# A change to a kernel

A Trainium2 kernel in raw Bass. Each change is traced through the code before it is run; then its result is given, and at the end why.

## The inputs

From the reference program:

~~~python
D_MODEL = 1024
BATCH = 1
SEQ = 256
DEPTH = 2
CHUNK = 64
Q_BLOCK = 128
N_A_LAYERS = DEPTH // 2
N_B_LAYERS = DEPTH - N_A_LAYERS
SSM_GROUP = 16
SSM_GROUPS = D_MODEL // SSM_GROUP
SSM_STATE = 64
DT_MIN = 0.001
DT_MAX = 0.1
N_HEADS = 16
QK_NOPE_DIM = 64
QK_ROPE_DIM = 32
V_HEAD_DIM = 64
Q_LORA_RANK = 256
KV_LORA_RANK = 256
ROPE_THETA = 10000.0
ATTN_SCALE = 1.0 / math.sqrt(QK_NOPE_DIM + QK_ROPE_DIM)
D_FF = ((8 * D_MODEL + 3 * 256 - 1) // (3 * 256)) * 256
EPS = 1e-6
HEAD_DIM = 64
MEM_LEN = 256
MEM_HEADS = 4
MEM_W = MEM_HEADS * HEAD_DIM
MIX_W = D_MODEL
BR_W = MIX_W - MEM_W
A_HEADS = BR_W // HEAD_DIM
B_HEADS = BR_W // (2 * HEAD_DIM)
LORA_W = 64
LORA_A = 64
N_A = DEPTH // 2
N_B = DEPTH - N_A
A_SHIFT = 3 * BR_W + LORA_W + LORA_A
A_IN = A_SHIFT + BR_W + 2 * MEM_W
B_IN = 2 * BR_W + 2 * MEM_W
NORM_EPS = 1e-6
LNX_EPS = 64e-5
_drawn_inputs = setup_inputs
def setup_inputs(seed=0):
    out = dict(first_inputs(seed))
    for name, value in second_inputs(seed + 1).items():
        if name != "x":
            out[name + "_2"] = value
    return out
def setup_inputs(seed=0):
    import zlib
    import numpy as np
    out = dict(_drawn_inputs(seed))
    spreads = {}
    factors = {'norm1_g': 7.839,
     'norm2_g': 2.709,
     's5_lam_re': 200.0,
     's5_b_glu': 8.0,
     'kv_ada_b': 3.423,
     'kv_norm_g': 8.0,
     'kv_a_norm_g': 8.0,
     'k_nope_norm_g': 8.0,
     'k_rope_norm_g': 8.0,
     'mla_q_norm_g': 8.0,
     'mla_q_nope_norm_g': 8.0,
     'mla_q_rope_norm_g': 8.0,
     'mem_norm_2': 8.0,
     'a_lnx_b_2': 22.008,
     'b_lam_k1_2': 25.53,
     'post_norm_2': 2.799,
     'a_w2_2': 8.0,
     'a_a0_2': 8.0,
     'a_a2_2': 3.308,
     'a_k_k_2': 8.0,
     'a_k_a_2': 8.0,
     'a_r_k_2': 2.908,
     'a_lnx_w_2': 8.0,
     'kv_norm_2': 8.0,
     'b_lam_q2_2': 2.921,
     'b_lam_k2_2': 32.109,
     'b_subln_2': 22.161}
    for name, (base, spread) in spreads.items():
        noise = np.random.default_rng([zlib.crc32(name.encode()), seed]).standard_normal(out[name].shape)
        drawn = base * np.exp(spread * noise) if base else spread * noise
        out[name] = __import__('jax').numpy.asarray(drawn.astype(out[name].dtype))
    for name, factor in factors.items():
        out[name] = (out[name] * factor).astype(out[name].dtype)
    return out
~~~

## The kernel

This version passes the check below. Parts that the changes do not touch are left out, as marked.

~~~python
from contextlib import ExitStack
import math
import numpy as np
import concourse.bass as bass
from concourse import mybir
F32 = mybir.dt.float32
I32 = mybir.dt.int32
ALU = mybir.AluOpType
ACT = mybir.ActivationFunctionType
AX_X = mybir.AxisListType.X
P = 128
T = 256
D = 1024
KC = D // P
# ... lines 15 to 35 left out
B_IN = 2 * BR + 2 * MW
HB = 6
LNX_EPS = 64e-5
CR = 64
NCR = T // CR
NU = NBR * NCR
LAM_INIT = 0.8 - 0.6 * math.exp(-0.3)
SLOTS = 6
LAG = 3
# ... lines 45 to 51 stand in the diff
ROUND = 1.5 * 2.0 ** 23
PI2_A = 6.28125
PI2_B = float((np.float32(TWO_PI - PI2_A).view(np.uint32) & np.uint32(0xFFFFF000)).view(np.float32))
PI2_C = float(np.float32(TWO_PI - PI2_A - PI2_B))
def alibi_slopes(n):
    def pow2(m):
        start = 2.0 ** (-8.0 / m)
        return [start ** (i + 1) for i in range(m)]
    if math.log2(n).is_integer():
        return pow2(n)
    c = 2 ** int(math.floor(math.log2(n)))
    return pow2(c) + pow2(2 * c)[0::2][: n - c]
def shape_constants():
# ... lines 65 to 67 left out
    parts["ones"] = np.ones((P, P))
# ... lines 69 to 103 left out
    for h, s in enumerate(np.array(alibi_slopes(HB), np.float32)):
# ... lines 105 to 108 left out
    at, cols = {}, 0
    for n, a in parts.items():
        at[n] = (cols, a.shape[1])
        cols += a.shape[1]
    return at, np.concatenate([np.asarray(a, np.float32) for a in parts.values()], axis=1)
CONST_AT, CONSTANTS = shape_constants()
# ... lines 115 to 118 left out
def vector_rows():
    tiles = [
        [("c", 8), ("ada_b", 96), ("kv_ada_b", 16)],
        [("norm1_g", 16), ("norm2_g", 16), ("s5_b_glu", 8), ("kv_norm_g", 8), ("kv_a_norm_g", 2),
# ... lines 123 to 129 left out
    for i, rows in enumerate(tiles):
# ... lines 131 to 136 left out
def blocks_kernel(nc, a, constants, out):
    ctx = ExitStack()
    with ctx:
# ... lines 140 to 145 left out
        c_act = sb("c_act", KC)
# ... lines 147 to 151 left out
        ring = sb("ring", RING * PANEL)
        aring = sb("aring", ARING * PANEL)
        acc = sb("acc", PANEL)
# ... lines 155 to 165 left out
        ada_landed = [done(f"ada_panel{i}_landed") for i in range(ARING + RING)]
# ... lines 167 to 178 left out
            def signals(self, name):
                made[name] = made.get(name, 0) + 1
                self.last = (done(name), made[name])
                return done(name), 1
# ... lines 183 to 203 left out
        def carve(base, n):
            return arena[:, base:base + n]
# ... lines 206 to 208 left out
        ident, ones, half = con("ident"), con("ones"), con("half")
        VEC_AT, VEC_N = vector_rows()
        VEC_LOADS = [sum(x[0] == i for x in VEC_AT.values()) for i in range(3)]
        def col(name, j):
            i, r, _ = VEC_AT[name]
            return vec[:, i * P + r + j:i * P + r + j + 1]
        def cols(name, j, k):
            i, r, _ = VEC_AT[name]
            return vec[:, i * P + r + j:i * P + r + j + k]
# ... lines 218 to 221 left out
        ADA_ORDER = [0, 1, 2, 3, 6, 4, 5]
# ... lines 223 to 227 left out
        ca_re, ca_im = [carve(i * CA_N, CA_N).rearrange("p (j k q) -> p j k q", k=L5, q=P5) for i in range(2)]
        xC_in = carve(0, 2048).rearrange("p (s n) -> p s n", s=L5)
        xC = carve(2048, 2048).rearrange("p (g s q) -> p g s q", s=L5, q=P5)
        o = 2 * 2048
        lam_rows = carve(o, 3 * P)[0:J5, :].rearrange("j (m n) -> j m n", n=P)
        group_rows = carve(o + 3 * P, 4 * P5)[0:G5, :].rearrange("g (m n) -> g m n", n=P5)
        group_rep = carve(o + 3 * P + 64, 4 * P)[0:G5, :].rearrange("g (m n) -> g m n", n=P)
        o += 7 * P + 64
        const5 = carve(o, CONST_HIDDEN - CONST_KEEP)
        o += CONST_HIDDEN - CONST_KEEP
        grp = carve(o, 4 * G5).rearrange("p (m g) -> p m g", g=G5)
        gmod = carve(o + 4 * G5, 2 * G5).rearrange("p (m g) -> p m g", g=G5)
        o += 6 * G5
        assert o <= 3 * 2048, o
        c_half = carve(3 * 2048, 2 * J5 * 2 * P5).rearrange("p (i j r q) -> p i j r q", i=2, r=2, q=P5)
        o = 2 * CA_N
        toep = carve(o, L5 * G5 * P5).rearrange("p (t n) -> p t n", t=L5)
        toep4 = carve(o, L5 * G5 * P5).rearrange("p (t g q) -> p t g q", t=L5, q=P5)
        row0 = toep[:, L5 - 1, 512:1024]
        o += L5 * G5 * P5
        raw = carve(o + 3 * 2048, 2048)
        aB = [carve(o + i * 2048, 2048).rearrange("p (i j n) -> p i j n", i=2, n=P) for i in range(2)]
        gC = carve(o, 2048).rearrange("p (h t n) -> p h t n", h=2, t=L5)
        wT = [x.rearrange("p (j i n) -> p j i n", i=2, n=P)
              for x in (carve(o + 2 * 2048, 2048), carve(o + 3 * 2048, 2048), carve(2048, 2048), carve(o + 2 * 2048, 2048))]
# ... lines 253 to 258 stand in the diff
        o += P
        bb = carve(o, 2 * J5 * P5).rearrange("p (i j q) -> p i j q", i=2, q=P5)
        o += 2 * J5 * P5
        powr = carve(o, 9 * J5).rearrange("p (k j) -> p k j", j=J5)
        o += 9 * J5
        ss = carve(o, 24).rearrange("p (m s) -> p m s", s=L5)
        o += 24
        assert o <= ARENA, o
        ct = acc[:, 0:1024].rearrange("p (i j q) -> p i j q", i=2, q=P5)
        bt = acc[:, 1024:2048].rearrange("p (i j q) -> p i j q", i=2, q=P5)
        small = stat[:, 0:21 * J5].rearrange("p (m j) -> p m j", j=J5)
        powi = stat[:, 21 * J5:30 * J5].rearrange("p (k j) -> p k j", j=J5)
        step4 = small[:, 0:4, :].rearrange("p (e i) j -> p e i j", e=2)
        row_late = rows[:, :]
        row_of = {0: row0, 1: row_late, 2: row_late}
        U = hT[:, :].rearrange("p (g c) -> p g c", c=C5)
        BU = sq[:, 2 * J5:].rearrange("p (c i j) -> p c i j", i=2, j=J5)
        kern = [x.rearrange("p (x n) -> p x n", n=P) for x in (sq[:, 0:512], carve(3 * 2048, 512))]
# ... lines 277 to 282 left out
        def ada_slot(i):
            if i < WIDE:
                return i % (ARING + RING), i // (ARING + RING) + 1
            slot = i % ARING
            earlier = sum(x % (ARING + RING) == slot for x in range(WIDE))
            return slot, earlier + (i - WIDE) // ARING + 1
# ... lines 289 to 291 left out
        def ada_picked(blk):
            return bank_of(("ada", blk)).rearrange("p (x y n) -> p y x n", y=4, n=32)[:, :, :, 0]
        def ada_taken(i):
            blk, k = i // KC, i % KC
            if i >= EARLY:
                return done("ada_used"), i - EARLY + 1
            if k == KC - 1:
                return filled_at(("row", blk))
            return done("early_used"), i - blk + 1
        class Carver:
            def __init__(self, base=0):
                self.o = base
            def __call__(self, n):
                self.o += n
                assert self.o <= ARENA, self.o
                return carve(self.o - n, n)
        NGU = FF // P
        NDN = NGU // 2
        hid = carve(ARENA - FF // P * T, FF // P * T).rearrange("p (n t) -> p n t", t=T)
        m1 = Carver(2 * (2 * T + 2 * MW))
        h2 = m1(KC * T).rearrange("p (k t) -> p k t", t=T)
        raw_h = carve(m1.o - KC * T, KC * (T + 1)).rearrange("p (k t) -> p k t", t=T + 1)
# ... lines 314 to 316 left out
        latent = [m1(2 * T).rearrange("p (k t) -> p k t", t=T) for _ in range(2)]
        latent_tok = [m1(2 * RKV).rearrange("p (b n) -> p b n", n=RKV) for _ in range(2)]
        krope_tok = m1(2 * DR).rearrange("p (b n) -> p b n", n=DR)
        k_tok1, q_tok1 = [m1(2 * H1 * DQK).rearrange("p (b h n) -> p b h n", b=2, n=DQK) for _ in range(2)]
# ... lines 321 to 340 left out
        mem_sq = acc[:, :].rearrange("p (k t) -> p k t", t=T)
        memn = [mem_sq, aring[:, 0:2 * D].rearrange("p (k t) -> p k t", t=T)]
        k_mem = [e2(2 * T).rearrange("p (m t) -> p m t", t=T) for _ in range(2)]
        v_mem = [e2(2 * MW).rearrange("p (b n) -> p b n", n=MW) for _ in range(2)]
# ... lines 345 to 365 left out
        k7, a7, v7, cum7, grow7, sig7, kk7, tmp7 = [tokens(r7(NB)) for _ in range(8)]
        lt7, x7, y7 = [units(r7(NB)) for _ in range(3)]
        lrb7, lak7 = [units(aring[:, i * NB:(i + 1) * NB]) for i in range(2)]
        v_tok = units(hT[:, 0:NB])
        k_tok = units(acc[:, 0:NB])
# ... lines 371 to 387 left out
        kT, qT = [tokens(f2(NB)) for _ in range(2)]
# ... lines 389 to 414 left out
        def memory(l):
# ... lines 416 to 418 left out
            def key(u):
                r, c, _ = head(u)
# ... lines 421 to 479 left out
        places += [carve(HEADS_AT + i * PANEL, PANEL) for i in range(RING)]
        order = list(range(2 * RING))
        uses = [[] for _ in places]
        place, turn, before = [], [], []
        for i, (_, _, key) in enumerate(weights):
# ... lines 485 to 497 left out
        ada_source = [kv_ada_w[k] if b == 6 else ada_w[b // 3][k, :, b % 3 * PANEL:(b % 3 + 1) * PANEL]
# ... lines 499 to 501 left out
        def _(eng):
            pe = Program("tensor")
            def mm(dst, w, x, first=True, last=True):
                return eng.matmul(dst, w, x, start=first, stop=last)
# ... lines 506 to 524 left out
            def coefficient_columns(m):
                rr = slice(2 * J5 * m, 2 * J5 * (m + 1))
                for h in range(2):
                    eng.wait_ge(*next_bank(("raw", m, h), "b"))
                    ps = bank_of(("raw", m, h)).rearrange("p (q x) -> p q x", x=2 * J5)
                    for q in range(P5 // 2):
# ... lines 531 to 534 left out
                        else:
                            for r in range(2):
                                src = raw[rr, (r * P5 + at) * N5:(r * P5 + at + 1) * N5]
                                last = mm(ps[r * N5:(r + 1) * N5, q, :], src, ident[rr, rr])
                    last.then_inc(*fills(("raw", m, h)))
            def keep_warm(n, pool="a"):
                b = POOLS[pool][turns[pool] % len(POOLS[pool])]
                eng.wait_ge(emptied[b], bank_uses[b])
                for _ in range(n):
                    mm(psum[:, b, 0:T], ones, const_sb[:, 0:T])
# ... lines 545 to 548 left out
            def ada_panels(first, n):
                for i in range(first, first + n):
                    blk, k = i // KC, i % KC
                    slot, _ = ada_slot(i)
                    if i == 0:
                        eng.wait_ge(done("c_act_ready"), 1)
                    eng.wait_ge(*ada_here(i))
                    if k == 0:
                        eng.wait_ge(*next_bank(("row", blk), "ada"))
                    ps = bank_of(("row", blk))
                    for x in range(4):
                        last = mm(ps[32 * x:32 * x + 32, :], c_act[:, k:k + 1].to_broadcast([P, 32]),
                                  early_slots[slot][:, x * 512:(x + 1) * 512], k == 0, k == KC - 1)
                    last.then_inc(*(fills(("row", blk)) if k == KC - 1 else pe.signals("early_used")))
            def row_columns(blk, row, pool):
                eng.wait_ge(*emptied_at(("row", blk)))
                eng.wait_ge(*next_bank(("ada", blk), pool))
                ps = bank_of(("ada", blk)).rearrange("p (x n) -> p x n", n=P)
                for x in range(4):
                    last = eng.transpose(ps[:, x, :], row[:, x * P:(x + 1) * P], ident)
                last.then_inc(*fills(("ada", blk)))
            def ada_rows(blk, pool="a"):
# ... lines 571 to 578 stand in the diff
                for h in range(2):
                    eng.wait_ge(*next_bank(("w", b, i, h), "s"))
                    ps = bank_of(("w", b, i, h)).rearrange("p (j n) -> p j n", n=P)
                    for j in range(4):
                        last = eng.transpose(ps[:, j, :], aB[b % 2][:, i, 4 * h + j, :], ident)
                    last.then_inc(*fills(("w", b, i, h)))
            def kernel_rows(b):
                if b == 0:
# ... lines 587 to 625 left out
            ada_panels(0, 2)
# ... lines 627 to 635 left out
            ada_panels(2, 1)
# ... lines 637 to 643 left out
            ada_panels(3, 1)
# ... lines 645 to 650 left out
            ada_panels(4, 1)
# ... lines 652 to 659 left out
            ada_panels(5, 1)
            inputs(1, 1)
            kernel_rows(1)
            ada_panels(6, 2)
            row_columns(0, row_of[0], "s")
# ... lines 665 to 669 left out
            ada_panels(8, 1)
            inputs(2, 1)
            kernel_rows(2)
            ada_panels(9, 3)
# ... lines 674 to 676 left out
            ada_panels(12, 1)
# ... lines 678 to 682 left out
            ada_panels(13, 1)
            vector_columns(1, "s")
            vector_columns(2, "s")
            ada_panels(14, 2)
            row_columns(1, row_of[1], "s")
            def y5_at(kh, r, k4, x):
                return bank_of(("y5", kh, r))[32 * k4:32 * k4 + 32, x * P:(x + 1) * P]
            def own_inputs(kh, r):
                eng.wait_ge(*next_bank(("y5", kh, r), "b"))
                for x in range(4):
                    for k4 in range(4):
# ... lines 694 to 708 stand in the diff
                kh = b // 2
                for x in range(4):
                    for i, c in enumerate((ca_re, ca_im)):
                        for k4 in (2 * (b % 2), 2 * (b % 2) + 1):
                            for r in range(2):
                                j, n5 = 16 * kh + 4 * k4 + x, slice(r * N5, (r + 1) * N5)
                                last = eng.matmul(y5_at(kh, r, k4, x), st[n5, :, i, j], c[n5, j, :, :], start=False,
                                                  stop=i == 1, skip_group_check=True)
# ... lines 717 to 739 left out
            state_outputs(2)
            for i in range(2):
                eng.wait_ge(*emptied_at(("gt", i)))
            for i in range(2):
                eng.wait_ge(*glu_w[i][1])
                eng.wait_ge(*next_bank(("glu", i), "b"))
                glu_part(i, glu_w[i][0], range(4))
            state_outputs(3)
# ... lines 748 to 754 stand in the diff
                eng.wait_ge(*emptied_at(("gt", i)))
            for i in range(4):
                glu_part(i, glu_w[i][0], range(4, 8) if i < 3 else range(8))
            def mean_square(key, chunks, src, sig, count, pool="a"):
                eng.wait_ge(*next_bank(key, pool))
                ps = bank_of(key)
                for k in range(chunks):
                    eng.wait_ge(done(sig), count(k))
                    last = mm(ps[:, 0:T], ones, src[:, k, :], k == 0, k == chunks - 1)
                last.then_inc(*fills(key))
            def mean_halves(key, n):
                eng.wait_ge(*next_bank(key))
                ps = bank_of(key)
                for h in range(2):
                    eng.wait_ge(done("square_halves"), 2 * n + h + 1)
                    last = mm(ps[:, 0:T], ones, sq_half[h], h == 0, h == 1)
# ... lines 771 to 786 left out
            def swiglu(l, h_base, extra):
# ... lines 788 to 803 left out
                for j in range(NDN):
# ... lines 805 to 820 left out
                    for m in range(2):
# ... lines 822 to 826 left out
                        for i, w in enumerate((g, u)):
# ... lines 828 to 868 left out
            def ada_beside(j):
                if j in (2, 4, 7):
                    ada_rows({2: 3, 4: 4, 7: 5}[j])
                if j in (3, 5, 8):
                    row_columns({3: 3, 5: 4, 8: 5}[j], row_late, "a")
# ... lines 874 to 894 left out
            ada_rows(6)
            row_columns(6, row_late, "a")
# ... lines 897 to 926 left out
            for i, (name, src) in enumerate((("ckvT", "kva"), ("cqT", "cqt"))):
# ... lines 928 to 931 left out
                for b in range(2):
                    eng.wait_ge(*emptied_at((src, b)))
# ... lines 934 to 1168 left out
            out0 = [panel() for _ in range(4)]
# ... lines 1170 to 1221 left out
            mm(ps[:, 0:2], ones, columns2[:, 32:34]).then_inc(*fills("lam2"))
# ... lines 1223 to 1303 left out
        def _(sp):
# ... lines 1305 to 1312 left out
            def load_vectors(tiles):
                for name, (tile, r, n) in VEC_AT.items():
                    if tile in tiles:
                        src, width = vector_source(name)
                        sp.dma_start(rows[r:r + n, tile * P:tile * P + width], src)\
                          .then_inc(done(f"vectors{tile}_landed"), 16)
            for dst, src in ((lam_rows[:, 0, :], a["s5_lam_re"][0].rearrange("(j r) n -> j (r n)", r=2)),
                             (lam_rows[:, 1, :], a["s5_lam_im"][0].rearrange("(j r) n -> j (r n)", r=2)),
                             (lam_rows[:, 2, 0:2], a["s5_log_dt"][0].rearrange("(j r) -> j r", r=2))):
                sp.dma_start(dst, src).then_inc(done("poles_landed"), 16)
            for m, x in enumerate(("s5_b_re", "s5_b_im")):
# ... lines 1324 to 1330 left out
            for m, x in enumerate(("s5_c_re", "s5_c_im")):
# ... lines 1332 to 1334 left out
            for m, x in enumerate(groups):
# ... lines 1336 to 1354 left out
            for i in range(RING):
                held = max(x for x in range(WIDE) if x % (ARING + RING) == ARING + i)
# ... lines 1357 to 1366 left out
        def _(eng):
# ... lines 1368 to 1371 left out
            def ts(dst, x, s1, s2, op0, op1=ALU.bypass):
                return V.tensor_scalar(dst, x, s1, s2, op0, op1)
            def stt(dst, x, s, y, op0, op1):
                return V.scalar_tensor_tensor(dst, x, s, y, op0, op1)
            ada_next = [EARLY]
            def ada_panel():
                i = ada_next[0]
                ada_next[0] += 1
                blk, k = i // KC, i % KC
# ... lines 1381 to 1393 stand in the diff
                dst, bias = ada[:, to * 16:to * 16 + 16], cols(name, at, 16)
                if blk < EARLY // KC:
                    eng.wait_ge(*emptied_at(("ada", blk)))
                    tt(dst, dst, bias, ALU.add).then_inc(*v.step())
                else:
                    eng.wait_ge(*filled_at(("ada", blk)))
                    tt(dst.rearrange("p (y x) -> p y x", x=4), ada_picked(blk), bias.rearrange("p (y x) -> p y x", x=4),
                       ALU.add).then_inc(*v.empties(("ada", blk)))
            def modulation(slot, layer, which, gain):
                g = gains[:, slot * KC:(slot + 1) * KC]
                stt(g, ada_cols(layer, which), 1.0, gain, ALU.add, ALU.mult).then_inc(*v.step())
                eng.wait_ge(*v.last)
                return g
# ... lines 1407 to 1429 left out
            V.memset(powr[:, 0, :], 1.0).then_inc(*v.step())
            V.memset(powi[:, 0, :], 0.0).then_inc(*v.step())
# ... lines 1432 to 1435 left out
            ts(small[:, 7, :], small[:, 6, :], 1.0 / TWO_PI, ROUND, ALU.mult, ALU.add).then_inc(*v.step())
            eng.wait_ge(*v.last)
            ts(small[:, 8, :], small[:, 7, :], -ROUND, None, ALU.add).then_inc(*v.step())
            for part in (PI2_A, PI2_B, PI2_C):
                eng.wait_ge(*v.last)
                stt(small[:, 6, :], small[:, 8, :], -part, small[:, 6, :], ALU.mult, ALU.add).then_inc(*v.step())
            eng.wait_ge(*v.last)
            ts(small[:, 6, :], small[:, 6, :], math.pi * (1 - 1e-7), -math.pi * (1 - 1e-7), ALU.min, ALU.max)\
                .then_inc(*v.step())
            eng.wait_ge(*v.last)
            ts(small[:, 7, :], small[:, 6, :], math.pi / 2, None, ALU.add).then_inc(*v.step())
            eng.wait_ge(*v.last)
            ts(small[:, 8, :], small[:, 7, :], math.pi, -TWO_PI, ALU.is_gt, ALU.mult).then_inc(*v.step())
# ... lines 1449 to 1451 left out
            ts(small[:, 7, :], small[:, 7, :], math.pi * (1 - 1e-7), -math.pi * (1 - 1e-7), ALU.min, ALU.max)\
# ... lines 1453 to 1455 left out
            tt(powr[:, 1, :], small[:, 9, :], small[:, 11, :], ALU.mult).then_inc(*v.step())
            tt(powi[:, 1, :], small[:, 9, :], small[:, 10, :], ALU.mult).then_inc(*v.step())
            eng.wait_ge(*v.last)
            ts(small[:, 14, :], powr[:, 1, :], -1.0, None, ALU.add).then_inc(*v.step())
            tt(small[:, 16, :], powi[:, 1, :], li, ALU.mult).then_inc(*v.step())
            tt(small[:, 17, :], powi[:, 1, :], lr, ALU.mult).then_inc(*v.step())
# ... lines 1462 to 1470 left out
            for m in (1, 2, 4):
                pr = powr[:, m, :].unsqueeze(1).to_broadcast([P, m, J5])
                pi = powi[:, m, :].unsqueeze(1).to_broadcast([P, m, J5])
                xr, xi = powr[:, 1:m + 1, :], powi[:, 1:m + 1, :]
# ... lines 1475 to 1481 left out
                tt(powr[:, m + 1:2 * m + 1, :], q[0], q[1], ALU.subtract).then_inc(*v.step())
                tt(powi[:, m + 1:2 * m + 1, :], q[2], q[3], ALU.add).then_inc(*v.step())
# ... lines 1484 to 1489 left out
            for i, (f0, f1) in enumerate(((fr, fi), (fi, fr))):
# ... lines 1491 to 1495 left out
            def products(js, ks, x, y, op, dst, half):
# ... lines 1497 to 1500 left out
                for t, (pw, co) in zip(q, (x, y)):
                    tt(t, pw[:, ks, js].rearrange("p k j -> p j k").unsqueeze(3).to_broadcast([P, n, L5, P5]),
                       co[:, js, :].unsqueeze(2).to_broadcast([P, n, L5, P5]), ALU.mult).then_inc(*v.step())
                eng.wait_ge(*v.last)
                return V.tensor_tensor(dst, q[0], q[1], op)
            def input_powers(b, parts=(0, 1)):
# ... lines 1507 to 1513 left out
                if 0 in parts:
                    products(js, k8, (powr, b0), (powi, b1), ALU.subtract, dst[:, 0], 0).then_inc(*v.signals("ab_ready"))
                if 1 in parts:
                    products(js, k8, (powr, b1), (powi, b0), ALU.add, dst[:, 1], 1).then_inc(*v.signals("ab_ready"))
# ... lines 1518 to 1544 left out
            stt(gmod[:, 1, :], gmod[:, 1, :], 1.0, grp[:, 0, :], ALU.add, ALU.mult).then_inc(*v.step())
# ... lines 1546 to 1558 left out
            V.tensor_copy(step4[:, 0, 0, :], powr[:, L5, :]).then_inc(*v.step())
            ts(step4[:, 0, 1, :], powi[:, L5, :], -1.0, None, ALU.mult).then_inc(*v.step())
            V.tensor_copy(step4[:, 1, 0, :], powi[:, L5, :]).then_inc(*v.step())
            V.tensor_copy(step4[:, 1, 1, :], powr[:, L5, :]).then_inc(*v.step())
# ... lines 1563 to 1566 left out
            rows5 = sq[:, :].rearrange("p (c n) -> p c n", n=2 * J5)
            for c in range(1, C5 - 1):
                stepped = v.last
                eng.wait_ge(*stepped)
                tt(rows5[:, c - 1:c + 1, :].rearrange("p i (e j) -> p e i j", j=J5), step4,
                   st[:, c, :, :].unsqueeze(1).to_broadcast([P, 2, 2, J5]), ALU.mult).then_inc(*v.step())
                turned5 = v.last
                eng.wait_ge(*turned5)
                V.tensor_reduce(st[:, c + 1, :, :].rearrange("p i j -> p (i j)"),
# ... lines 1576 to 1588 stand in the diff
                for m in range(2):
                    k = 2 * i + m
                    tt(sq3[:, k, :], sq3[:, k, :], hT3[:, k, :], ALU.mult).then_inc(*v.step())
                    eng.wait_ge(*v.last)
                    stt(xT3[:, k, :], sq3[:, k, :], ada_cols(0, 2)[:, k:k + 1], xT3[:, k, :], ALU.mult, ALU.add)\
                        .then_inc(*v.signals("x_ready"))
            def inverse_root(key):
                eng.wait_ge(*emptied_at(key))
                V.reciprocal(rstd, stat[:, T:2 * T]).then_inc(*v.step())
                eng.wait_ge(*v.last)
            def scale_chunks(dst, gain, sig, chunks=KC, src=xT3):
                for k in range(chunks):
                    stt(dst[:, k, :], src[:, k, :], gain[:, k:k + 1], rstd, ALU.mult, ALU.mult)\
                        .then_inc(*v.signals(sig))
            def swiglu(l, extra):
# ... lines 1604 to 1612 left out
                stt(hid[:, 0, :], stat[:, 0:T], columns[:, 1:2], hid[:, 0, :], ALU.add, ALU.mult)\
# ... lines 1614 to 1621 left out
                for c in range(KC):
                    eng.wait_ge(*filled_at(("dn", l, c // 2)))
                    ps = bank_of(("dn", l, c // 2)).rearrange("p (m t) -> p m t", t=T)
                    stt(xT3[:, c, :], ps[:, c % 2, :], ada_cols(l, 5)[:, c:c + 1], xT3[:, c, :], ALU.mult, ALU.add)\
                        .then_inc(*(v.empties(("dn", l, c // 2)) if c % 2 else v.step()))
                    if l and c % 2:
                        eng.wait_ge(*v.last)
                        ts(raw_a[:, c, :], xT3[:, c, :], cols("pre_norm_2", 0, KC)[:, c:c + 1], None, ALU.mult)\
                            .then_inc(*v.signals("raw_ready1"))
            def attend(at, steps=None):
                for u in steps or range(at.n + LAG + 1):
# ... lines 1633 to 1637 left out
                    if 1 <= u <= at.n:
# ... lines 1639 to 1643 left out
                        ts(x, x, at.soft[:, 2, w:w + 1], None, ALU.mult).then_inc(*v.signals("prob_" + at.name))
# ... lines 1645 to 1654 left out
            def ada_beside(c):
                for _ in range(2 if c < 10 else 1):
                    ada_panel()
                if c in (7, 11, 17):
                    ada_bias({7: 3, 11: 4, 17: 5}[c])
            swiglu(0, ada_beside)
            eng.wait_ge(*v.last)
            gk = modulation(1, "kv", 1, cols("kv_norm_g", 0, KC))
            gq = modulation(2, 1, 1, cols("norm1_g", KC, KC))
            inverse_root(("ms", 2))
            scale_chunks(hT3, gk, "h_scaled")
            ada_bias(6)
# ... lines 1667 to 1670 left out
            for b in range(2):
                ts(angle[:, 0, b, :], con("inv_freq"), pos_f[:, b:b + 1], None, ALU.mult).then_inc(*v.step())
            ang = [angle[:, i, :, :] for i in range(3)]
            eng.wait_ge(*v.last)
            ts(ang[1], ang[0], 1.0 / TWO_PI, ROUND, ALU.mult, ALU.add).then_inc(*v.step())
            eng.wait_ge(*v.last)
            ts(ang[1], ang[1], -ROUND, None, ALU.add).then_inc(*v.step())
            for part in (PI2_A, PI2_B, PI2_C):
                eng.wait_ge(*v.last)
                stt(ang[0], ang[1], -part, ang[0], ALU.mult, ALU.add).then_inc(*v.step())
            eng.wait_ge(*v.last)
            ts(ang[0], ang[0], math.pi * (1 - 1e-7), -math.pi * (1 - 1e-7), ALU.min, ALU.max).then_inc(*v.step())
            eng.wait_ge(*v.last)
            ts(ang[1], ang[0], math.pi / 2, None, ALU.add).then_inc(*v.step())
            eng.wait_ge(*v.last)
            ts(ang[2], ang[1], math.pi, -TWO_PI, ALU.is_gt, ALU.mult).then_inc(*v.step())
# ... lines 1687 to 1689 left out
            ts(ang[1], ang[1], math.pi * (1 - 1e-7), -math.pi * (1 - 1e-7), ALU.min, ALU.max)\
                .then_inc(*v.signals("rotary_angles"))
            eng.wait_ge(done("latent_squares"), 6)
            for i, n in enumerate((RKV, DR, RQ)):
                x = slice(2 * i, 2 * i + 2)
                ts(latent_ss[:, 1, x], latent_ss[:, 0, x], 1.0 / n, EPS, ALU.mult, ALU.add)\
# ... lines 1696 to 1699 left out
            for l in range(2):
                scale_chunks(memn[l], cols("mem_norm_2", l * KC, KC), "memn_ready", src=memT)
# ... lines 1702 to 1729 left out
            ts(head_ss[:, 1, :, 0:H1], head_ss[:, 0, :, 0:H1], 1.0 / DN, EPS, ALU.mult, ALU.add)\
# ... lines 1731 to 1739 left out
            ts(gain_rows[:, 1, :], gain_rows[:, 1, :], SCALE1, None, ALU.mult).then_inc(*v.step())
# ... lines 1741 to 1748 left out
            for at, n in ((H1, DN), (2 * H1, DR)):
                ts(head_ss[:, 1, :, at:at + H1], head_ss[:, 0, :, at:at + H1], 1.0 / n, EPS, ALU.mult, ALU.add)\
# ... lines 1751 to 1769 left out
            for t in range(H1 + HEAD_LAG + 1):
# ... lines 1771 to 1776 left out
                if 1 <= t <= H1:
# ... lines 1778 to 1781 left out
                    for u, lo, hi in ((2 * h, 0, P), (2 * h + 1, P, 3 * P)):
                        x = head_p[:, h % 4, lo:hi]
                        ts(x, x, soft[:, 2, u:u + 1], None, ALU.mult).then_inc(*v.signals("prob_mla"))
# ... lines 1785 to 1788 left out
            g = modulation(0, 1, 4, cols("norm2_g", KC, KC))
            V.tensor_copy(raw_h[:, :, T], ada_cols(1, 3)).then_inc(*v.signals("raw_shift"))
            for c in range(KC):
                eng.wait_ge(*filled_at(("wo1", c // 2)))
                ps = bank_of(("wo1", c // 2)).rearrange("p (m t) -> p m t", t=T)
                stt(xT3[:, c, :], ps[:, c % 2, :], ada_cols(1, 2)[:, c:c + 1], xT3[:, c, :], ALU.mult, ALU.add)\
                    .then_inc(*(v.empties(("wo1", c // 2)) if c % 2 else v.step()))
                if c % 2:
                    eng.wait_ge(*v.last)
                    ts(raw_h[:, c, 0:T], xT3[:, c, :], g[:, c:c + 1], None, ALU.mult).then_inc(*v.signals("raw_ready1"))
# ... lines 1799 to 1805 left out
            ts(keep, cols("a_shift_mu_2", 0, 19), -1.0, 1.0, ALU.mult, ALU.add).then_inc(*v.step())
            keep_k = columns2[:, 19:25]
            ts(keep_k, cols("a_k_a_2", 0, 6), -1.0, 1.0, ALU.mult, ALU.add).then_inc(*v.step())
# ... lines 1809 to 1812 left out
            scale_chunks(hT3, cols("pre_norm_2", 0, KC), "h_scaled")
# ... lines 1814 to 1817 left out
            def add_shifted(panels):
                for i in panels:
# ... lines 1820 to 1825 left out
                    for c in SHIFTED[i]:
                        dst = (rt7[:, c, :] if c < 6 else k7[:, c - 6, :] if c < 12 else v7[:, c - 12, :] if c < 18
                               else lora_in)
                        stt(dst, ps[:, c % 2, :], keep[:, c:c + 1], shifted[:, pos % 2, c % 2, 0:T], ALU.mult, ALU.add)\
# ... lines 1830 to 1832 left out
            for c in range(NBR):
                ts(kk7[:, c, :], k7[:, c, :], col("a_k_k_2", c), None, ALU.mult).then_inc(*v.step())
# ... lines 1835 to 1844 left out
            for c in range(NBR):
                ts(grown7[:, c, :], a7[:, c, :], col("a_k_a_2", c), keep_k[:, c:c + 1], ALU.mult, ALU.add)\
                    .then_inc(*v.step())
            for i in range(3):
# ... lines 1849 to 1851 left out
                ts(flat(tmp7[:, 2 * i:2 * i + 2, :]), ps, 1e-12, None, ALU.max).then_inc(*v.empties(key))
# ... lines 1853 to 1862 left out
            for c in range(NBR):
                stt(tmp7[:, c, :], rt7[:, c, :], col("a_r_k_2", c), k7[:, c, :], ALU.mult, ALU.mult)\
# ... lines 1865 to 1870 left out
            stt(flat(at7), flat(kk7), -1.0, flat(at7), ALU.mult, ALU.mult).then_inc(*v.signals("scaled7"))
# ... lines 1872 to 1895 left out
            for l in range(1, 6):
                for g in range(NU // 8):
                    us = slice(8 * g, 8 * g + 8)
                    pair = [(key, x) for key, x in (("lx", x7), ("ly", y7)) if not (key == "lx" and l == 5)]
                    for key, _ in pair:
                        eng.wait_ge(*filled_at((key, l, g)))
                    for key, x in pair:
                        b, _ = use[(key, l, g)]
# ... lines 1904 to 1910 left out
            def gated_bonus(cs):
                for c in cs:
                    stt(v7[:, c, :], v7[:, c, :], col("a_lnx_b_2", c), gateT[:, c, :], ALU.add, ALU.mult)\
                        .then_inc(*v.step())
            def gated_gain(cs):
                for c in cs:
                    ts(kk_gain[:, c, :], gateT[:, c, :], col("a_lnx_w_2", c), None, ALU.mult).then_inc(*v.step())
# ... lines 1918 to 1941 left out
            for i in range(3):
# ... lines 1943 to 1945 left out
                stt(flat(yc7[:, two, :]), ps, -1.0 / HD, flat(yT7[:, two, :]), ALU.mult, ALU.add)\
# ... lines 1947 to 1950 left out
            ts(stat[h12, 0:T], bank_of("var7")[h12, 0:T], 1.0 / HD, LNX_EPS, ALU.mult, ALU.add).then_inc(*v.empties("var7"))
# ... lines 1952 to 1963 left out
            for c in range(KC + 1):
                if c < KC:
                    stt(yP[:, c, :], yP[:, c, :], cols("post_norm_2", 0, KC)[:, c:c + 1], rstd, ALU.mult, ALU.mult)\
# ... lines 1967 to 1974 left out
            ts(subln, col("b_subln_2", 0), 1.0 - LAM_INIT, None, ALU.mult).then_inc(*v.step())
# ... lines 1976 to 1978 left out
            scale_chunks(h_kv, cols("kv_norm_2", 0, KC), "h_scaled")
# ... lines 1980 to 1984 left out
            scale_chunks(hT3, cols("pre_norm_2", KC, KC), "h_scaled")
            minus_lam = columns2[:, 36:37]
            eng.wait_ge(*emptied_at("lam2"))
            stt(minus_lam, columns2[:, 34:35], -1.0, columns2[:, 35:36], ALU.mult, ALU.add).then_inc(*v.step())
            eng.wait_ge(*v.last)
            ts(minus_lam, minus_lam, -LAM_INIT, None, ALU.add).then_inc(*v.step())
            eng.wait_ge(done("alibi_landed"), 16)
            def diff_steps(steps):
                for u in steps:
                    if u < ND:
# ... lines 1995 to 1998 left out
                        for c in range(2):
# ... lines 2000 to 2002 left out
                            stt(x, ps[:, 0:w], HD ** -0.5, alibi[:, h, b, 0:w], ALU.mult, ALU.add)\
# ... lines 2004 to 2007 left out
                    if 1 <= u <= ND:
# ... lines 2009 to 2015 left out
                        ts(x[:, 0], x[:, 0], soft2[:, 2, u:u + 1], None, ALU.mult).then_inc(*v.step())
                        eng.wait_ge(*v.last)
                        stt(x[:, 0], x[:, 1], soft2[:, 3, u:u + 1], x[:, 0], ALU.mult, ALU.add)\
# ... lines 2019 to 2025 left out
            ts(stat[0:HB, 0:T], bank_of("sub")[0:HB, 0:T], 1.0 / P, EPS, ALU.mult, ALU.add).then_inc(*v.empties("sub"))
# ... lines 2027 to 2029 left out
            for i in range(3):
                key = ("rstd_o", i)
                eng.wait_ge(*filled_at(key))
                for h in (2 * i, 2 * i + 1):
                    stt(mixT[1][:, h, :], mixT[1][:, h, :], subln, bank_of(key)[:, h % 2 * T:(h % 2 + 1) * T],
# ... lines 2035 to 2051 left out
            for i in range(4):
                n = slice(i % 2 * 512, i % 2 * 512 + 512)
                stt(out_rows[:, i // 2, n], y_rows[:, i // 2, n], row_rms[:, 2, i // 2:i // 2 + 1], out_rows[:, i // 2, n],
                    ALU.mult, ALU.add).then_inc(*v.signals("result_ready"))
        @block.scalar
        def _(eng):
# ... lines 2058 to 2070 left out
            act(c_act[:, :], cols("c", 0, KC), ACT.Silu).then_inc(*s.signals("c_act_ready"))
# ... lines 2072 to 2077 left out
            for h in range(2):
# ... lines 2079 to 2084 left out
                act(ct[:, :, :, qs], ps, ACT.Copy).then_inc(*s.empties(key))
# ... lines 2086 to 2092 left out
            def take_row(blk, row):
                eng.wait_ge(*filled_at(("row", blk)))
                act(row, bank_of(("row", blk)), ACT.Copy).then_inc(*s.empties(("row", blk)))
            def take_columns(blk):
                eng.wait_ge(*filled_at(("ada", blk)))
                to = ADA_ORDER[blk]
                act(ada[:, to * 16:to * 16 + 16].rearrange("p (y x) -> p y x", x=4), ada_picked(blk), ACT.Copy)\
                    .then_inc(*s.empties(("ada", blk)))
# ... lines 2101 to 2153 left out
            take_row(0, row_of[0])
# ... lines 2155 to 2162 left out
            take_inputs(3, 1)
            take_kernel(1)
            take_chunks(2)
            take_kernel_columns(1)
            take_chunks(3)
            for i in (1, 2):
                eng.wait_ge(*filled_at(("vec", i)))
                act(vec[:, i * P:i * P + VEC_N[i]], bank_of(("vec", i))[:, 0:VEC_N[i]], ACT.Copy)\
# ... lines 2171 to 2182 stand in the diff
                ps = bank_of(("glu", i)).rearrange("p (m t) -> p m t", t=T)
                for m in range(2):
                    k = 2 * i + m
                    act(sq3[:, k, :], ps[:, m, :], ACT.Sigmoid, bias=col("s5_b_glu", k))\
                        .then_inc(*(s.empties(("glu", i)) if m else s.step()))
                for k in (2 * i, 2 * i + 1):
                    eng.wait_ge(done("x_ready"), k + 1)
                    act(raw_h[:, k, 0:T], xT3[:, k, :], ACT.Identity, scale=gains[:, k:k + 1])\
# ... lines 2191 to 2193 left out
            def squares(r):
                for pair in range(4):
# ... lines 2196 to 2203 left out
                    if r == 3:
                        act(raw_a[:, 2 * pair, :], xT3[:, 2 * pair, :], ACT.Identity,
                            scale=cols("pre_norm_2", 0, KC)[:, 2 * pair:2 * pair + 1]).then_inc(*s.signals("raw_ready0"))
# ... lines 2207 to 2246 left out
            swiglu(0, lambda c: take_row({5: 3, 9: 4, 15: 5}[c], row_late) if c in (5, 9, 15) else None)
# ... lines 2248 to 2255 left out
            for m, names in enumerate((("k_nope_norm_g", "k_rope_norm_g"), ("mla_q_nope_norm_g", "mla_q_rope_norm_g"))):
# ... lines 2257 to 2260 left out
            take_row(6, row_late)
# ... lines 2262 to 2292 left out
            for i, (key, gain) in enumerate((("ckvT", "kv_a_norm_g"), ("cqT", "mla_q_norm_g"))):
# ... lines 2294 to 2373 left out
            def gate(c):
                key, k = ("a_in", c // 2), c - 19 if c < 25 else c - 21
                src = bank_of(key)[:, c % 2 * T:(c % 2 + 1) * T] if c != 19 else a9[:, 1, :]
                act(gateT[:, k, :], src, ACT.Silu)\
# ... lines 2378 to 2449 left out
            for pair in range(4):
                eng.wait_ge(done("post_added"), 2 * (pair + 1))
                for k in (2 * pair, 2 * pair + 1):
                    act(hT3[:, k, :], xT3[:, k, :], ACT.Identity, scale=cols("kv_norm_2", 0, KC)[:, k:k + 1])\
# ... lines 2454 to 2531 left out
        def _(eng):
            g = Program("gpsimd")
            def ada_load(i):
                slot, turn_ = ada_slot(i)
                if turn_ > 1:
                    eng.wait_ge(*ada_taken(max(x for x in range(i) if ada_slot(x)[0] == slot)))
                eng.dma_start(early_slots[slot], ada_source[i]).then_inc(ada_landed[slot], 16)
            G = nc.gpsimd
            G.memset(c_half, 0.0).then_inc(*g.signals("halves_clear"))
            for t in range(3, L5 - 1):
                G.memset(toep[0:P - P5 * (t + 1), t, :], 0.0).then_inc(*g.signals("toeplitz_clear"))
            eng.wait_ge(done("b_landed"), 16 * 2)
            for i in range(14):
                ada_load(i)
            def output_powers(b, i, temp):
                js, k9 = slice(b * BJ, (b + 1) * BJ), slice(1, L5 + 1)
                dst = (ca_re, ca_im)[i][:, js]
                temp = temp.rearrange("p (j k q) -> p j k q", k=L5, q=P5)
                if g.last:
                    eng.wait_ge(*g.last)
                for to, pw, co in ((dst, powr, ct[:, i]), (temp, powi, ct[:, 1 - i])):
                    G.tensor_tensor(to, pw[:, k9, js].rearrange("p k j -> p j k").unsqueeze(3).to_broadcast([P, BJ, L5, P5]),
                                    co[:, js, :].unsqueeze(2).to_broadcast([P, BJ, L5, P5]), ALU.mult).then_inc(*g.step())
                eng.wait_ge(*g.last)
                G.tensor_tensor(dst, dst, temp, (ALU.add, ALU.subtract)[i]).then_inc(*g.signals("ca_ready"))
            ahead, behind = sq[:, 1024:2048], tmp5[:, 0:1024]
            for h in range(2):
                eng.wait_ge(*emptied_at(("raw", 1, h)))
            eng.wait_ge(done("xc_squares"), 8)
            eng.wait_ge(*filled_at("xstat"))
            eng.wait_ge(*filled_at("grp"))
            output_powers(0, 1, ahead)
            ada_load(14)
            ada_load(15)
            eng.wait_ge(done("xc_scaled"), 8)
            for h in range(2):
# ... lines 2568 to 2580 stand in the diff
            output_powers(2, 1, behind)
            for i in range(2):
                output_powers(3, i, behind)
            for i in range(EARLY, len(ada_source)):
                ada_load(i)
            eng.wait_ge(done("ada_used"), len(ada_source) - EARLY)
            eng.dma_start(mem_nat, a["mem_2"][0].rearrange("(b p) d -> p b d", p=P)).then_inc(done("mem_landed"), 16)
            for l in range(2, 6):
                if l == 2:
                    eng.wait_ge(done("inverse_ready"), 6)
                    eng.wait_ge(*filled_at(("b_tok", 2)))
                else:
                    eng.wait_ge(*filled_at(("lt", l - 2, 2)))
                at, _ = CONST_AT["levels_t"]
                mask = masks7[:, at - CONST_MASK + l * CR:at - CONST_MASK + (l + 1) * CR]
                G.tensor_tensor(lt_m7[l % 2], lt7, mask.unsqueeze(1).to_broadcast([P, NU, CR]), ALU.mult)\
# ... lines 2597 to 2610 left out
~~~

## The check

Each version is built for the chip and then run in the instruction-level simulator with its race detector on. The run must end, and the outputs must be finite and agree with the reference within bounds. A version can fail by a data race, a semaphore race, a deadlock, NaN or inf, wrong values, a read of memory that it has not written, or a refusal by the build. The simulator fills memory that was never written with NaN and refuses most reads of bytes that still belong to an earlier tile. The race detector takes semaphore waits and drains, with what follows from them, as order. Queue order serves between TensorE's matmuls and transposes, except in the row-tile case below; on another engine it does not order a compute instruction's write after an earlier compute instruction's read, whatever the distance. It also counts as data races, when nothing orders them, two engines on one PSUM bank and 32-partition quadrant, reads included; two matmuls from different row tiles of one tiling mode into one bank and quadrant; and two Pool instructions in which different Q7 cores both read or both write the same 16 partitions, the cores being counted from each operand's start partition. A wait on an engine's compute instruction covers its earlier compute instructions. Most reads of SBUF or PSUM bytes last written under another tensor's name are refused, padding included.

## Change 1, to the kernel above

~~~diff
--- before.py
+++ after.py
@@ -45,7 +45,7 @@
 RING = 4
 PANEL = 2048
 ARING = 2
-EARLY = 24
+EARLY = 16
 WIDE = 24
 ARENA = 30168
 TWO_PI = 2.0 * math.pi
@@ -253,6 +253,7 @@
         st = carve(o + 2 * 2048, C5 * 64).rearrange("p (c i j) -> p c i j", i=2, j=J5)
         o += 4 * 2048
         tmp5 = carve(o, 4 * 1024)
+        acc_early = carve(o + 2048, 2048)
         skip = acc[:, 1024:1024 + G5 * P5][0:P5, :]
         o += 4 * 1024
         spread8 = carve(o, P)
@@ -571,8 +572,9 @@
                 eng.wait_ge(done("ada_used"), KC * (blk - EARLY // KC + 1))
                 eng.wait_ge(*next_bank(("row", blk), pool))
                 ps = bank_of(("row", blk))
+                src = acc_early if blk == EARLY // KC else acc[:, :]
                 for x in range(4):
-                    last = mm(ps[32 * x:32 * x + 32, :], ones[:, 0:32], acc[:, x * 512:(x + 1) * 512])
+                    last = mm(ps[32 * x:32 * x + 32, :], ones[:, 0:32], src[:, x * 512:(x + 1) * 512])
                 last.then_inc(*fills(("row", blk)))
             def inputs(b, i):
                 eng.wait_ge(done("ab_ready"), 2 * b + i + 1)
@@ -694,15 +696,12 @@
                         g = 32 * kh + 8 * k4 + 2 * x + r
                         eng.matmul(y5_at(kh, r, k4, x), U[:, g, :], toep4[:, :, g, :], start=x == 0, stop=False,
                                    skip_group_check=True)
-            ada_panels(16, 4)
             eng.wait_ge(done("toeplitz_clear"), L5 - 1)
             for i in range(2):
                 eng.wait_ge(*emptied_at(("kernT", i)))
                 eng.wait_ge(done(f"toeplitz{i}_landed"), 16 * (L5 - 1))
                 for r in range(2):
                     own_inputs(i, r)
-                ada_panels(20 + 2 * i, 2)
-            row_columns(2, row_of[2], "s")
             def state_outputs(b):
                 eng.wait_ge(done("states_ready"), 1)
                 eng.wait_ge(done("ca_ready"), 2 * (b + 1))
@@ -748,7 +747,9 @@
             eng.wait_ge(*glu_w[2][1])
             eng.wait_ge(*next_bank(("glu", 2), "ada"))
             glu_part(2, glu_w[2][0], range(4))
+            ada_rows(2, "s")
             gelu_columns(1)
+            row_columns(2, row_of[2], "s")
             eng.wait_ge(*glu_w[3][1])
             eng.wait_ge(*next_bank(("glu", 3), "b"))
             for i in range(2, 4):
@@ -1381,13 +1382,14 @@
                 slot, turn_ = ada_slot(i)
                 eng.wait_ge(ada_landed[slot], 16 * turn_)
                 w = early_slots[slot]
+                sums = acc_early if blk == EARLY // KC else acc[:, :]
                 if k == 0:
                     if blk > EARLY // KC:
                         eng.wait_ge(*filled_at(("row", blk - 1)))
-                    ts(acc[:, :], w, c_act[:, 0:1], None, ALU.mult).then_inc(*v.signals("ada_used"))
+                    ts(sums, w, c_act[:, 0:1], None, ALU.mult).then_inc(*v.signals("ada_used"))
                 else:
                     eng.wait_ge(done("ada_used"), i - EARLY)
-                    stt(acc[:, :], w, c_act[:, k:k + 1], acc[:, :], ALU.mult, ALU.add).then_inc(*v.signals("ada_used"))
+                    stt(sums, w, c_act[:, k:k + 1], sums, ALU.mult, ALU.add).then_inc(*v.signals("ada_used"))
             def ada_bias(blk):
                 to = ADA_ORDER[blk]
                 name, at = ("ada_b", 16 * to) if to < 6 else ("kv_ada_b", 0)
@@ -1576,13 +1578,15 @@
                                 rows5[:, c - 1:c + 2, :].rearrange("p i n -> p n i"), AX_X, ALU.add)\
                     .then_inc(*(v.signals("states_ready") if c == C5 - 2 else v.step()))
             ada_bias(1)
-            ada_bias(2)
-            eng.wait_ge(*v.last)
-            modulation(0, 0, 4, cols("norm2_g", 0, KC))
+            for i in range(KC):
+                ada_panel()
             key = ("gt", 3)
             eng.wait_ge(*filled_at(key))
             V.tensor_copy(hT[:, 4 * T:8 * T].rearrange("p (k c t) -> p t k c", c=C5, t=L5)[:, 4:8],
                           bank_of(key).rearrange("p (t k c) -> p t k c", t=4, k=4)).then_inc(*v.empties(key))
+            ada_bias(2)
+            eng.wait_ge(*v.last)
+            modulation(0, 0, 4, cols("norm2_g", 0, KC))
             V.tensor_copy(raw_h[:, :, T], ada_cols(0, 3)).then_inc(*v.signals("raw_shift"))
             for i in range(4):
                 eng.wait_ge(*emptied_at(("glu", i)))
@@ -2171,12 +2175,11 @@
                     .then_inc(*s.empties(("vec", i)))
             take_row(1, row_of[1])
             take_columns(1)
-            take_row(2, row_of[2])
-            take_columns(2)
             take_gelu(0)
             take_gelu_columns(0)
             take_gelu_columns(1)
             take_gelu(1)
+            take_row(2, row_of[2])
             take_gelu_columns(2)
             for i in range(4):
                 eng.wait_ge(*filled_at(("glu", i)))
@@ -2568,13 +2571,11 @@
                 for y in range(2):
                     eng.wait_ge(*filled_at(("xT", h, y)))
             output_powers(0, 0, ahead)
-            for i in range(16, 22):
+            for i in range(16, WIDE):
                 ada_load(i)
             eng.wait_ge(done("u_ready"), 2)
             output_powers(1, 0, behind)
             output_powers(1, 1, behind)
-            ada_load(22)
-            ada_load(23)
             eng.wait_ge(*filled_at(("bu", 2)))
             output_powers(2, 0, behind)
             eng.wait_ge(*filled_at(("kernT", 1)))
~~~

### Trace

1. The hunks in order.
 - `EARLY` goes 24 to 16: moves the boundary used by `ada_taken`, `ada_next`, `ada_rows`, `ada_bias` and every other line naming `EARLY`.
 - `acc_early = carve(o + 2048, 2048)`: new name over the upper half of `tmp5`.
 - `ada_rows`: block 2 sums `acc_early` through `ones` into bank ("row", 2).
 - Tensor: `ada_panels(16, 4)`, `ada_panels(20 + 2 * i, 2)` and the old `row_columns(2, ...)` removed.
 - Tensor: `ada_rows(2, "s")` and `row_columns(2, ...)` added around `gelu_columns(1)`.
 - Vector `ada_panel`: block 2 accumulates in `acc_early`.
 - Vector: eight `ada_panel()` after the states; `ada_bias(2)` and the modulation move behind the `("gt", 3)` copy.
 - Scalar: `take_row(2)` moves later, `take_columns(2)` goes.
 - Pool: `range(16, WIDE)` in one loop, the later loads of 22 and 23 removed.

2. Sizes. P5 = 16, G5 = 64, J5 = 32 and L5 = 8 give CA_N = 4096. `toep` ends at column 16384 and `tmp5` is columns 24576 to 28672. `acc_early` is 26624 to 28672. `spread8` starts at 28672, so the new view stays inside `tmp5`. Does Pool write there? Its `behind` is `tmp5[:, 0:1024]`, columns 24576 to 25600. Disjoint. Nothing is added to the arena.

3. First bytes of `acc_early`. At i = 16, k = 0, `ts(sums, w, c_act[:, 0:1], ...)` writes all 2048 columns, and k = 1 to 7 read them after `done("ada_used")` at i − 16 (1 to 7). The tensor side waits for 8 × (2 − 2 + 1) = 8. Earlier Vector products in `tmp5` precede on the same engine, and the state loop's waits on `v.last` cover them. `hid` (from 30168 − 5632 = 24536) overlaps the view. Its layer-0 writes take banks that the tensor engine fills after `ada_rows(2)`, as far as the printed lines show. Closed there.

4. Block 2's row and columns. The tensor engine runs `ada_rows(2)`, `gelu_columns(1)`, `row_columns(2)`. Scalar runs `take_gelu(1)`, `take_row(2)`, `take_gelu_columns(2)`. `row_columns(2)` waits for the emptied row bank, which `take_row(2)` supplies without needing the later columns. Vector copies ("gt", 3) first and only then calls `ada_bias(2)`. With EARLY // KC = 2 that takes the `else` branch: it waits for ("ada", 2) and reads PSUM itself, emptying the bank. No cycle appears.

5. Is `row_late` overwritten too early? `take_row(2)` waits for ("row", 2), filled after `row_columns(1)` on the tensor queue, so that reader is covered.

6. Do the early Pool loads deadlock? `ada_load(22)` has slot 22 % 6 = 4 with previous panel 16, so it waits for `ada_used` at 1; 23 waits for 2. Vector reaches panel 16 after the states and `ada_bias(1)`. On the printed lines neither needs `output_powers(1, ...)`, whose `ca_ready` is awaited by `state_outputs`. The wait is met.

7. Counts at the first trips. Panel 16: slot 4, turn 3, `ada_landed[4]` at 48. Panel 22: slot 4, turn 4, 64. Panel 23: slot 5, 64. Panel 24: slot 0, earlier = 4 (0, 6, 12, 18), turn 5, 80. In the intended program each panel is loaded once. Are there other users of `EARLY` on Pool?

8. Yes, a loop among them: `for i in range(EARLY, len(ada_source)):` with `ada_load(i)`, after `output_powers(3, i, behind)`. The diff ends its Pool hunk above that line. `len(ada_source)` is 7 × 8 = 56. Before, the loop ran 24 to 55; now it runs 16 to 55. The new `range(16, WIDE)` already loads 16 to 23, so those eight panels are loaded a second time.

9. Second load of 16, by hand. `ada_slot(16)` is (4, 3), so `turn_ > 1` and it waits for `ada_taken(10)`: `done("early_used")` at 10 − 1 + 1 = 10, met long before. The DMA then writes `early_slots[4]` and adds 16 to `ada_landed[4]`. What holds that slot? The first load of 22, which Vector reads as `w` at `ada_used` 7, and then a weight panel of the SP loop that computes `held` = 22 for i = 2 (22 % 6 = 4 = ARING + 2).

10. Is the second load ordered after the first load of 22 or after Vector's read? Between them Pool waits for `u_ready`, ("bu", 2), ("kernT", 1) and its own `g.last`. The printed first load of 22 waits for `ada_used` 1, the first load of 23 for 2. None of these follows panel 22's landing or `ada_used` 7. The Trainium skill's DMA page says two DMAs through the same engine are not ordered and that only the completion semaphore orders them. So two DMA writes of one slot, and a DMA write against Vector's read, are left unordered.

11. The rest of the duplicates. 17 goes to slot 5, which holds 23, with the same gap. 18 and 19 go to slots 0 and 1; 20 and 21 to slots 2 and 3, where their waits are for panels 14 and 15, long used. SP refills slots 2 to 5 once panels 20 to 23 are taken, so weights can be overwritten by ada panels as well. No printed line separates the two.

12. Semaphores suffer too. `ada_landed[4]` gets 16 for the first 22 and 16 for the second 16, both possibly in flight while Vector waits for 64; the DMA page warns that a shared count can then pass before the data has landed. `ada_landed[0]` reaches 80 by the second load of 18, so Vector's wait for panel 24 can pass on the wrong load. This is a semaphore race on its own, and wrong values would follow if neither were reported.

13. Weighing. The accumulator view, the bank order and the loop counts hold. The unchanged `range(EARLY, ...)` loads panels 16 to 23 again into slots whose later contents are still being written or read, with waits already satisfied. That is structural, on every schedule. The clash on the slot's bytes comes with the DMA's write, ahead of its increment, so the forecast is a data race, with a semaphore race as the nearest alternative.

Verdict before the run: it fails with a data race (chance of passing: 4 in 100).

### Result

The version failed with a data race.

~~~text
RaceCondition: Single-core race (core 0)
WRITE(ring) without proper synchronization with prior op READ(ring) which is DVE instruction #172, but this WRITE is only synchronized with DVE instructions through #167. The current op is SDMA packets on SWDGE queue 0 (qPoolDynamic) engines 0,1,2,3,4,5,6,7,8,9,10,11,12,13,14,15 (#24 on engine 0).
Prior Instruction I-6166 : DVE TensorScalarPtr wait:S[ada_used]>=6 out=[dt.float32@arena_set+26624:[[30168, 128], [1, 2048]]] in=[dt.float32@ring_set+4096:[[8192, 128], [1, 2048]], dt.float32@c_act_set+6:[[8, 128], [1, 1]], dt.float32@arena_set+26624:[[30168, 128], [1, 2048]]] op0=AluOpType.mult reverse0=False op1=AluOpType.add reverse1=False apply_transpose=False is_tensor_scalar_addr=False is_scalar_tensor_tensor=True is_tensor_tensor_scan=False negate_second_output=False  update:S[ada_used]++1
Current Instruction I-8729 :  PL DMACopy wait:S[early_used]>=10 out=[dt.float32@ring_set+4096:[[8192, 128], [1, 2048]]] in=[dt.float32@in_ada_w_set+4096:[[6144, 128], [1, 2048]]] queue=qPoolDynamic mode=Copy oob_is_err=True cce_op=AluOpType.bypass single_packet=False ant_dge_precooked=False  update:S[ada_panel4_landed]+=16
~~~

## Trying a fix

Steps 8 to 10 found it: `range(EARLY, len(ada_source))` loads panel 16 again. That DMA waits for `early_used` 10 and writes `ring` at 4096, while I-6166, the read of panel 22 (`ada_used` 6), may still run. The late loop must start at `WIDE`.

~~~diff
--- before.py
+++ after.py
@@ -2583,5 +2583,5 @@
             for i in range(2):
                 output_powers(3, i, behind)
-            for i in range(EARLY, len(ada_source)):
+            for i in range(WIDE, len(ada_source)):
                 ada_load(i)
             eng.wait_ge(done("ada_used"), len(ada_source) - EARLY)
~~~

Panels 16 to 23 are now loaded once and 24 to 55 follow, so slot 4 lands at 48 for panel 16 and 64 for panel 22. Vector still raises `ada_used` 40 times, eight early and 32 beside the first swiglu, matching the final wait for 56 − 16. The remaining risk is a second fault in left-out lines: a bank order in pool "s", or a user of the arena under `acc_early`. Neither shows on printed lines. Chance of passing: 84 in 100.

The patched version passed the check.

The run confirms the cause and cures the fault: panels 16 to 23 are loaded once and 24 to 55 follow, with no wait added and no part of the change given up. It also bears out the bank order and the arena under `acc_early`, in the simulator only; the patched version was not run on a chip. The 32 panels "beside the first swiglu" rest partly on left-out lines of that loop.

## Why change 1 failed

The deciding rule comes from the code's waits and the Trainium skill's DMA page: the DMA engines do not wait on semaphores, so only a wait that Pool makes before it issues the DMA can put the write after Vector's read. Before the change `EARLY` and `WIDE` were both 24, so the late loop began where the early loads ended. A chip is exposed too: the slot can change under the Vector read, or after weights land there.

The trace in hindsight. The forecast was right, by the real cause. Steps 8 to 10 decided it, and they hold. Recounted: columns 26624 and 24536, the landed counts 48, 64 and 80, and 56 panels all hold.

Step 12's semaphore fault is real in the code (a second load of 18 brings `ada_landed[0]` to 80), but the message does not show it; the patched version loads each panel once and lacks it. Steps 3 and 4 rested partly on left-out lines about `hid` and the banks; the stop at this race settled neither, and the patched version, which keeps both, passed.

To carry over. When a constant that marks a boundary is moved, follow every loop that uses it, and check that two loops with separate bounds still load each DMA panel exactly once. A slot's wait that looks back to an older panel says nothing about the newer one now in it.
